# A change to a kernel

A Trainium2 kernel in raw Bass for eight cores. Each change is traced through the code before it is run; then its result is given, and at the end why.

## The inputs

From the reference program:

~~~python
D_MODEL = 1024
BATCH = 1
SEQ = 1024
DEPTH = 1
CHUNK = 64
EPS = 1e-6
SSM_HEADS = 16
SSM_HEAD_DIM = 64
SSM_WIDTH = SSM_HEADS * SSM_HEAD_DIM
SSM_GROUPS = 2
D_STATE = 128
SSM_CONV = 4
XBC_WIDTH = SSM_WIDTH + 2 * SSM_GROUPS * D_STATE
ATTN_HEADS = 16
KV_HEADS = 4
HEAD_DIM = 64
ATTN_WIDTH = ATTN_HEADS * HEAD_DIM
KV_WIDTH = KV_HEADS * HEAD_DIM
WINDOW = 128
WINDOW_CHUNKS = WINDOW // CHUNK
ROPE_DIMS = HEAD_DIM // 4
ROPE_THETA = 500000.0
MIX_WIDTH = SSM_WIDTH + ATTN_WIDTH
IN_WIDTH = SSM_WIDTH + XBC_WIDTH + SSM_HEADS + ATTN_WIDTH + 2 * KV_WIDTH
D_FF = 2816
FFN_CONV = 3
kernel_name = 'hymba_ssd_swa_sink_convglu_block'
_drawn_inputs = setup_inputs
def setup_inputs(seed: int = 0) -> dict:
    key = jax.random.key(seed)
    ks = jax.random.split(key, 20)
    f32 = jnp.float32
    x = jax.random.normal(ks[0], (BATCH, SEQ, D_MODEL), f32)
    offset = jax.random.randint(ks[1], (BATCH, 1), 0, 1024) * CHUNK
    positions = (offset + jnp.arange(SEQ)[None, :]).astype(jnp.int32)
    norm_mix = 1.0 + 0.02 * jax.random.normal(ks[2], (DEPTH, D_MODEL), f32)
    w_in = jax.random.normal(ks[3], (DEPTH, D_MODEL, IN_WIDTH), f32) * D_MODEL ** -0.5
    conv_w = jax.random.normal(ks[4], (DEPTH, SSM_CONV, XBC_WIDTH), f32) * SSM_CONV ** -0.5
    conv_b = 0.02 * jax.random.normal(ks[5], (DEPTH, XBC_WIDTH), f32)
    dt0 = jnp.exp(jax.random.uniform(ks[6], (DEPTH, SSM_HEADS), f32, np.log(1e-3), np.log(1e-1)))
    dt_bias = dt0 + jnp.log(-jnp.expm1(-dt0))
    a_log = jnp.log(jax.random.uniform(ks[7], (DEPTH, SSM_HEADS), f32, 1.0, 16.0))
    d_skip = 1.0 + 0.1 * jax.random.normal(ks[8], (DEPTH, SSM_HEADS), f32)
    ssm_norm = 1.0 + 0.02 * jax.random.normal(ks[9], (DEPTH, SSM_WIDTH), f32)
    q_norm = 1.0 + 0.02 * jax.random.normal(ks[10], (DEPTH, HEAD_DIM), f32)
    k_norm = 1.0 + 0.02 * jax.random.normal(ks[11], (DEPTH, HEAD_DIM), f32)
    sinks = 0.5 * jax.random.normal(ks[12], (DEPTH, ATTN_HEADS), f32)
    w_out = jax.random.normal(ks[13], (DEPTH, MIX_WIDTH, D_MODEL), f32) * MIX_WIDTH ** -0.5
    norm_ffn = 1.0 + 0.02 * jax.random.normal(ks[14], (DEPTH, D_MODEL), f32)
    w_ffn_in = jax.random.normal(ks[15], (DEPTH, D_MODEL, 2 * D_FF), f32) * D_MODEL ** -0.5
    ffn_conv_w = jax.random.normal(ks[16], (DEPTH, FFN_CONV, D_FF), f32) * FFN_CONV ** -0.5
    ffn_conv_b = 0.02 * jax.random.normal(ks[17], (DEPTH, D_FF), f32)
    w_ffn_out = jax.random.normal(ks[18], (DEPTH, D_FF, D_MODEL), f32) * D_FF ** -0.5
    return {'x': x, 'positions': positions, 'norm_mix': norm_mix, 'w_in': w_in,
            'conv_w': conv_w, 'conv_b': conv_b, 'dt_bias': dt_bias, 'a_log': a_log,
            'd_skip': d_skip, 'ssm_norm': ssm_norm, 'q_norm': q_norm, 'k_norm': k_norm,
            'sinks': sinks, 'w_out': w_out, 'norm_ffn': norm_ffn, 'w_ffn_in': w_ffn_in,
            'ffn_conv_w': ffn_conv_w, 'ffn_conv_b': ffn_conv_b, 'w_ffn_out': w_ffn_out}
def setup_inputs(seed=0):
    import zlib
    import numpy as np
    out = dict(_drawn_inputs(seed))
    spreads = {}
    factors = {'norm_mix': 2.829,
     'conv_b': 2.997,
     'ssm_norm': 4.523,
     'q_norm': 8.0,
     'k_norm': 8.0,
     'sinks': 8.0,
     'norm_ffn': 4.507,
     'ffn_conv_b': 6.382,
     'd_skip': 40.526}
    for name, (base, spread) in spreads.items():
        noise = np.random.default_rng([zlib.crc32(name.encode()), seed]).standard_normal(out[name].shape)
        drawn = base * np.exp(spread * noise) if base else spread * noise
        out[name] = __import__('jax').numpy.asarray(drawn.astype(out[name].dtype))
    for name, factor in factors.items():
        out[name] = (out[name] * factor).astype(out[name].dtype)
    return out
~~~

## The kernel

This version passes the check below. Parts that the changes do not touch are left out, as marked.

~~~python
from contextlib import ExitStack
import numpy as np
import concourse.bass as bass
from concourse import mybir
F32 = mybir.dt.float32
F32R = mybir.dt.float32r
I32 = mybir.dt.int32
ACT = mybir.ActivationFunctionType
ALU = mybir.AluOpType
AX = mybir.AxisListType
NCORES = 8
P = 128
L = 1024
# ... lines 14 to 18 left out
SSM_H, SSM_P, SSM_G, STATE, SSM_CONV = 16, 64, 2, 128, 4
SSM_W = SSM_H * SSM_P
Q_H, KV_H, HD, CHUNK = 16, 4, 64, 64
GRP = Q_H // KV_H
ROPE = HD // 4
RH = ROPE // 2
# ... lines 25 to 33 left out
OWN = L // NCORES
HALO = FFN_CONV - 1
NE = OWN + HALO
E0 = L - NE
KEY0 = L - 2 * P
NKEY = L - KEY0
QPAD = 8
NQ, QC0 = OWN + QPAD, L - OWN - QPAD
CC0 = E0 - 4
NC_ = L - CC0
NCH = 256
NCHUNK = L // NCH
PRE_T = KEY0 // P
# ... lines 47 to 66 left out
WINDOWS = [("k", 0), ("k", 1), ("v", 0), ("v", 1), ("C", 0), ("C", 1)] + [("q", n) for n in range(8)]
LATE_WINDOWS = [("z", n) for n in range(8)]
COLUMNS = {"k": (KEY0, NKEY), "v": (KEY0, NKEY), "C": (CC0, NC_), "q": (QC0, NQ), "z": (E0, NE)}
NPAIR = len(WINDOWS) // 2
PAIRS = (WINDOWS + LATE_WINDOWS)[::2]
BLOCKS = [("B", g) for g in range(SSM_G)] + [("x", j) for j in range(NK)]
UNITS = WINDOWS + BLOCKS + LATE_WINDOWS + [("attn", m) for m in range(NK)] + [("ssm", m) for m in range(NK)] + FFN_ORDER
UNIT = {name: n for n, name in enumerate(UNITS)}
NU = len(UNITS)
U_OUT = UNIT["attn", 0]
SPLIT = [UNIT[name] for name in BLOCKS] + [UNIT[name] for name in FFN_ORDER if name[0] != "gate"]
# ... lines 78 to 82 left out
VEC, _n = {}, 0
for _name, _w in (("g_mix", NK), ("g_ffn", NK), ("g_ssm", NK), ("conv_w", NBX * SSM_CONV), ("conv_b", NBX), ("ffn_w", NF * FFN_CONV),
                  ("ffn_b", NF), ("gq", 1), ("gq_pair", 1), ("gk", 1), ("gk_pair", 1), ("dskip", NK), ("valid", NT), ("inv_freq", 1),
                  ("sink", 8), ("sink_halo", 1), ("dt_bias", SSM_H), ("a_log", SSM_H), ("key_mask", CHUNK)):
    VEC[_name] = slice(_n, _n + _w)
# ... lines 88 to 94 stand in the diff
def slot(u):
    return u % EARLY_SLOTS if u < U_OUT else (u - U_OUT + EARLY_SLOTS) % SLOTS
SLOT_COUNT = [sum(slot(v) == slot(u) for v in range(u + 1)) for u in range(NU)]
BEFORE = [max((v for v in range(u) if slot(v) == slot(u)), default=SPLIT[NB - 1] if u >= U_OUT else None) for u in range(NU)]
PRIOR = [max((m for m in range(n) if buf(m) == buf(n)), default=NB - 1 if n >= NB else None) for n in range(len(SPLIT))]
USED = [sum(v not in SPLIT for v in range(u + 1)) for u in range(NU)]
class Chain:
    def __init__(self, eng, sem):
        self.eng, self.sem, self.n = eng, sem, 0
    def link(self, ins, meanwhile=lambda: None):
        ins.then_inc(self.sem, 1)
        self.n += 1
        meanwhile()
        self.eng.wait_ge(self.sem, self.n)
def over(ap, n):
    return ap.unsqueeze(1).to_broadcast([ap.shape[0], n, ap.shape[1]])
def each(ap, n):
    return ap.unsqueeze(2).to_broadcast([ap.shape[0], ap.shape[1], n])
def share(nc, ctx, *groups):
    size = lambda group: sum(-(-int(np.prod(shape[1:])) // 8) * 8 for _, shape, _ in group)
    most, out = max(size(g) for g in groups), {}
    for n, group in enumerate(groups):
        last = n == len(groups) - 1
        with ExitStack() as brief:
# ... lines 119 to 121 left out
            if last and size(group) < most:
                ctx.enter_context(nc.sbuf_tensor(f"rest_of_{group[0][0]}", [P, most - size(group)], F32))
    return out
def build():
# ... lines 126 to 136 left out
    sb = lambda name, shape, dt=F32: ctx.enter_context(nc.sbuf_tensor(name, shape, dt))
    sem = lambda name: ctx.enter_context(nc.semaphore(name))
    vec, cst = sb("vec_sb", [P, NVEC]), sb("cst_sb", [P, NCST])
# ... lines 140 to 147 left out
    qT, kT, vt, xn = (own[n] for n in ("qT", "kT", "vt", "x_ext_sb"))
# ... lines 149 to 161 left out
    t1, t2, t3, t4 = (sb(f"dt_{n}", [P, NT, SSM_H]) for n in range(4))
    dt, dA, wx, ea = sb("dt_sb", [P, NT, SSM_H]), sb("dA", [P, NT, SSM_H]), sb("wx", [P, NT, SSM_H]), sb("ea", [P, SSM_H])
    nacs = sb("nacs", [P, 2, SSM_H])
    ones_r, key_mask = sb("ones_r", [P, P], F32R), sb("key_mask", [P, CHUNK], F32R)
    scan_size = 2 * NT * P + 2 * 4 * NE + 2 * 2 * NE
# ... lines 167 to 178 stand in the diff
                   ("cb", [P, SSM_G, 2, NE], F32), ("S", [P, SSM_W], F32), ("acsD0", [P, 2, NE], F32R), ("acsD1", [P, 2, NE], F32R),
                   ("acsT", [P, NE], F32R)],
                  [("h2", [P, NK, NE], F32), ("gate0", [P, NE], F32), ("gate1", [P, NE], F32), ("ssm_part0", [P, NE], F32),
                   ("ssm_part1", [P, NE], F32), ("cv0", [P, OWN], F32), ("cv1", [P, OWN], F32), ("hidf0", [P, OWN], F32), ("hidf1", [P, OWN], F32)]
                  + [(f"hid{n}", [P, 2, OWN], F32R) for n in range(DOWN_LAG)] + [("o", [P, D], F32), ("h2s", [P, NK, 2, OWN], F32R)]
# ... lines 184 to 190 left out
    kraw, vraw = (before_b[:, n * 2 * NKEY:(n + 1) * 2 * NKEY].rearrange("p (m t) -> p m t", m=2) for n in range(2))
    posi, dtT = S[:, 0:NKEY].bitcast(I32), conv[1]
    wave, ang = (S[:, NKEY:3 * NKEY].rearrange("p (w t) -> p w t", w=2), S[:, 3 * NKEY:])
    spins = cb[:, :, :, :].rearrange("p g t n -> p (g t n)")[:, 0:2 * NKEY].rearrange("p (w t) -> p w t", w=2)
    craw = before_b[:, 4 * NKEY:4 * NKEY + 2 * NC_].rearrange("p (m t) -> p m t", m=2)
    x_sq = [sq.rearrange("p (k t) -> p k t", k=NK) for sq in (flat3(zy)[:, 0:NK * NCH], three["conv"][:, :, :].rearrange("p a b -> p (a b)"))]
    k_wave, q_wave = turns, rest[:, :, 0:NQ]
    first = share(nc, ctx, [("hT", [P, NK, 2, L], F32R)], [("ahead_of_x", [P, (NK - 1) * 2 * L], F32), ("x_first", [P, NK, NCH], F32)],
                  [(f"raw{s}", [P, D], F32) for s in range(EARLY_SLOTS, SLOTS)] + [("w_hi2", [P, D], F32R), ("w_lo2", [P, D], F32R)]
                  + [("mixS", [P, NK, NE], F32), ("zr", [P, NK, NE], F32), ("x_own", [P, NK, NE], F32)])
    hT, mixS, zr, xe = (first[n] for n in ("hT", "mixS", "zr", "x_own"))
    xnT, zr = zr[:, :, :].rearrange("p k t -> p (k t)")[:, 0:D], zr[:, :, :]
    x_first = first["x_first"]
    w_hi, w_lo = w_hi + [first["w_hi2"]], w_lo + [first["w_lo2"]]
# ... lines 205 to 211 stand in the diff
    flat = lambda ap: ap.rearrange("p a b -> p (a b)")
    two = lambda ap, n: ap.rearrange("p (a b) -> p a b", a=2, b=n)
    chunk = lambda i: (i - 1) % NCHUNK
    chunk_cols = lambda i: slice(chunk(i) * NCH, (chunk(i) + 1) * NCH)
    h_chunk = lambda i, part, ks: hT[:, ks, part, chunk_cols(i)]
    h_full = x_sb[:, chunk(0)]
    k_half = [slice(0, NK // 2), slice(NK // 2, NK)]
    x_sums = [pu[:, i % 2, 0:NCH] for i in range(NCHUNK)]
    e_sums = pt[:, 0, 0:NE]
    rs_ps = pt[:, 1, 2 * P:3 * P]
    tiles = flat(pt[:, :, :]).rearrange("p (t c) -> p t c", c=P)
    marks = flat(pa[:, 2:, :]).rearrange("p (n c) -> p n c", c=P)
    heads_out = pa[:, 2, :]
    v_tiles = flat(pu[:, :, :]).rearrange("p (n c) -> p n c", c=P)
    k_sums_ps = pu[:, 1, NCH:NCH + 8]
    q_sums_ps = pu[:, 0, 8 * QPAD:8 * QPAD + 17]
    pair_bank = lambda p: pa[:, p % 4 if p < NPAIR else (p - NPAIR) % 2, :]
    decay_ps = pu[:, 1, 0:2 * NE]
    stat_cols = [slice(16, 17), slice(0, 8), slice(8, 16)]
    sink_of = [vec[:, VEC["sink_halo"]], vec[:, VEC["sink"]], vec[:, VEC["sink"]]]
    nsink_of = [nsink[:, 8:9], nsink[:, 0:8], nsink[:, 0:8]]
    part_q = [QPAD, CHUNK, CHUNK]
    part_at = [0, 8 * QPAD, 8 * QPAD + 8 * CHUNK]
# ... lines 235 to 241 stand in the diff
    x_in = [sem(f"x_in{n}") for n in range(NCHUNK + 1)]
    gain_in, wdt_scaled = sem("gain_in"), sem("wdt_scaled")
    raw_in = [sem(f"raw_in{n}") for n in range(SLOTS)]
    w_hi_done, w_lo_done, used, split_used, taken = (sem(n) for n in ("w_hi_done", "w_lo_done", "used", "split_used", "taken"))
    eps_set, x_squared, x_scaled, x_halved, x_summed, rms_done, rs_done, h_hi, h_lo, h_kept = (
# ... lines 247 to 256 stand in the diff
                         "sums", "r_exp", "acs_done"))
    rest_sums, ones_set = sem("rest_sums"), sem("ones_set")
    s_mm, ntop_done, exp_done, prob_done, prob_turned, probT_done, pv_mm, aT_done = (
        sem(n) for n in ("s_mm", "ntop_done", "exp_done", "prob_done", "prob_turned", "probT_done", "pv_mm", "aT_done"))
    half_done, pre_done, conv_begun, conv_done, silu, turned_x, tile_read, cb_mm, st_mm, st_copied = (
        sem(n) for n in ("half_done", "pre_done", "conv_begun", "conv_done", "silu", "turned_x", "tile_read", "cb_mm", "st_mm", "st_copied"))
    spread_done, decay_mm, seg_done, w_exp, c_exp, W_done, Ce_done, xd_done, y_mm, y_done = (
        sem(n) for n in ("spread_done", "decay_mm", "seg_done", "w_exp", "c_exp", "W_done", "Ce_done", "xd_done", "y_mm", "y_done"))
    z_silu, gated, y_sq, e_added, e_summed, e_rms, e_rs_done, mixS_done = (
        sem(n) for n in ("z_silu", "gated", "y_sq", "e_added", "e_summed", "e_rms", "e_rs_done", "mixS_done"))
    attn_added, xn_done, xn_sq, h2_done, xn_turned, xnT_done = (
        sem(n) for n in ("attn_added", "xn_done", "xn_sq", "h2_done", "xn_turned", "xnT_done"))
    rs_turned, token_rs_done = sem("rs_turned"), sem("token_rs_done")
    h2_hi, h2_lo, value_copied, value_turned = (sem(n) for n in ("h2_hi", "h2_lo", "value_copied", "value_turned"))
    gate_read, cv_begun, cv_done, cv_silu, hidf_done, hid_hi, hid_lo, left_made, o_left, o_right = (
        sem(n) for n in ("gate_read", "cv_begun", "cv_done", "cv_silu", "hidf_done", "hid_hi", "hid_lo", "left_made", "o_left", "o_right"))
    def wait_used(eng, u):
        eng.wait_ge(used, USED[u])
    def wait_raw(eng, u):
        eng.wait_ge(raw_in[slot(u)], 16 * SLOT_COUNT[u])
    def x_dead(eng):
        eng.wait_ge(h_kept, 1)
        eng.wait_ge(h_lo, 2 * NCHUNK)
        eng.wait_ge(x_squared, 2 * NCHUNK)
        eng.wait_ge(dt_mm, NCHUNK)
    with ctx, nc.Block() as block:
        @block.sync
        def _(sp):
            def unit(u):
                if u == U_OUT:
                    sp.wait_ge(split_used, NB)
                    sp.dma_start(xe[:, :, :], xe_d).then_inc(xe_in, 16)
                if BEFORE[u] in SPLIT and slot(u) >= EARLY_SLOTS and u < U_OUT + SLOTS:
                    sp.wait_ge(split_used, NB)
                elif BEFORE[u] in SPLIT:
                    sp.wait_ge(w_lo_done, SPLIT.index(BEFORE[u]) + 1)
                elif BEFORE[u] is not None:
                    wait_used(sp, BEFORE[u])
# ... lines 295 to 300 stand in the diff
                unit(h)
            sp.dma_start(vec[:, NK:], vec_d[:, NK:]).then_inc(vec_in, 16)
            unit(2)
            sp.dma_start(posi[:, :], pos_d).then_inc(pos_in, 16)
# ... lines 305 to 308 left out
            x_chunk(2)
            sp.dma_start(wdt[:, :, :], wdt_d).then_inc(wdt_in, 16)
            sp.dma_start(cst[:, :], cst_d).then_inc(cst_in, 16)
            unit(6)
# ... lines 313 to 318 stand in the diff
                sp.wait_ge((o_left, o_right)[n], 1)
                sp.dma_start(out_d[:, cols], o[:, cols]).then_inc(out_stored, 16)
            sp.wait_ge(out_stored, 32)
        @block.scalar
        def _(act):
# ... lines 324 to 328 left out
            def square_x(i):
                if i >= 2:
                    act.wait_ge(x_summed, i - 1)
                for h in range(2):
                    act.wait_ge(x_in[i + 1 if i else h], 16)
                    src = x_sb[:, chunk(i), k_half[h]] if i else x_first[:, k_half[h]]
                    nc.scalar.activation(x_sq[i % 2][:, k_half[h]], src, ACT.Square).then_inc(x_squared, 1)
# ... lines 336 to 352 left out
            def gained(dst, src, gain, k, sem_):
                nc.scalar.activation(dst[:, k, :], src[:, k, :], ACT.Copy, scale=one(gain, k)).then_inc(sem_, 1)
# ... lines 355 to 364 left out
            def copy_probT(a):
                act.wait_ge(prob_turned, a + 1)
                n = 1 if a == 0 else 8
                nc.scalar.activation(probT[:, 0:n, :], marks[:, 0:n, :], ACT.Copy).then_inc(probT_done, 1)
# ... lines 369 to 381 left out
            def decay_exps(j):
# ... lines 383 to 388 left out
                nc.scalar.activation(Ce[j % 2][:, :, :], two(decay_ps, NE), ACT.Exp).then_inc(c_exp, 1)
            def copy_cb(g):
                act.wait_ge(cb_mm, g + 1)
                nc.scalar.activation(cb[:, g], two(pt[:, 0, 0:2 * NE], NE), ACT.Copy).then_inc(st_copied, 1)
# ... lines 393 to 411 left out
            def copy_value(g):
# ... lines 413 to 415 left out
                nc.scalar.activation(vsb[g % 2][:, 0:WIDTH[g]], pa[:, 2 + g % 2, 0:WIDTH[g]], ACT.Copy).then_inc(value_copied, 1)
            def copy_xnT(h):
                act.wait_ge(xn_turned, NK)
                nc.scalar.activation(xnT[:, h * 512:(h + 1) * 512], pu[:, h, :], ACT.Copy).then_inc(xnT_done, 1)
# ... lines 420 to 432 left out
            nc.scalar.activation(he[:, :, :], x_sb[:, chunk(0), :, NCH - NE:], ACT.Copy).then_inc(h_kept, 1)
# ... lines 434 to 437 left out
            act.wait_ge(taken, 1)
            act.wait_ge(vec_in, 16)
            nc.scalar.activation(ksq[:, :, :], kraw[:, :, :], ACT.Square).then_inc(k_sq, 1)
            for b in range(2 + NK):
# ... lines 442 to 450 left out
                if b == 1:
                    act.wait_ge(v_turned, 1)
                    nc.scalar.activation(vt[:, :, :], flat(pu[:, :, :])[:, 0:3 * KV_H * HD].rearrange("p (r c) -> p r c", r=3), ACT.Copy).then_inc(v_done, 1)
                    act.wait_ge(c_conv, 1)
                    nc.scalar.activation(CT[:, :, :], cconv[:, :, :], ACT.Silu).then_inc(c_silu, 1)
# ... lines 456 to 460 left out
                if b == 3:
                    wait_used(act, UNIT["q", 7])
                    nc.scalar.activation(qsq[:, :], qraw[:, :], ACT.Square).then_inc(q_sq, 1)
                if b in (5, 7, 9):
                    copy_probT((b - 5) // 2)
                if b == 2:
                    act.wait_ge(rest_sums, 1)
                    nc.scalar.activation(t4[:, 0:PRE_T, :], pa[:, 2, 0:PRE_T * SSM_H].rearrange("p (t h) -> p t h", h=SSM_H), ACT.Exp).then_inc(r_exp, 1)
# ... lines 469 to 478 left out
            act.wait_ge(taken, len(PAIRS))
# ... lines 480 to 522 left out
        @block.gpsimd
        def _(pool):
            c = Chain(pool, pool_step)
            def inverse_root(dst, src, n):
                c.link(nc.gpsimd.tensor_tensor(dst, src, power[:, 0:n], ALU.pow))
# ... lines 528 to 536 stand in the diff
                nc.gpsimd.tensor_tensor(acsD[j % 2][0:SPREAD, :, :], over(acsT[0:SPREAD, :].bitcast(F32), 2), each(fold[0:SPREAD, 2 * j:2 * j + 2], NE), ALU.mult).then_inc(spread_done, 1)
            def scan_step(j):
                g = j // (NK // SSM_G)
                pool.wait_ge(c_exp, j + 1)
                nc.gpsimd.tensor_tensor(Ce[j % 2][:, :, :], Ce[j % 2][:, :, :], over(CT[:, g, :], 2), ALU.mult).then_inc(Ce_done, 1)
# ... lines 542 to 551 left out
            c.link(nc.gpsimd.memset(acsT[:, :].bitcast(F32), 0.0))
            for b in range(2 + NK):
                if b == 1:
                    pool.wait_ge(waved, 1)
                    for dst, at, gain in ((k_wave, 0, "gk"), (q_wave, NKEY - NQ, "gq")):
# ... lines 557 to 566 stand in the diff
                    spread_acs(1)
# ... lines 568 to 573 stand in the diff
                if b == 3:
                    pool.wait_ge(q_ms_done, 1)
                    nc.gpsimd.tensor_tensor(q_rs[:, :], q_ms[:, :], power[:, 0:17], ALU.pow).then_inc(q_rs_done, 1)
                if b >= 2:
                    skip(b - 2)
# ... lines 579 to 582 left out
            nc.gpsimd.tensor_tensor(zr[:, 0, :], zr[:, 0, :], zr[:, NK - 1, :], ALU.add).then_inc(e_added, 1)
# ... lines 584 to 587 left out
            nc.gpsimd.tensor_tensor(zr[:, 0, :], zr[:, 0, :], zr[:, NK - 1, :], ALU.add).then_inc(e_added, 1)
        @block.vector
        def _(dve):
# ... lines 591 to 594 left out
            def scale_x():
                dve.wait_ge(gain_in, 16)
                for k in range(NK):
                    if k % 4 == 0:
                        dve.wait_ge(x_in[k // 4], 16)
                    nc.vector.tensor_scalar(x_sb[:, chunk(0), k], x_first[:, k], one("g_mix", k), None, ALU.mult).then_inc(x_scaled, 1)
            def halve_x(i):
# ... lines 602 to 605 left out
                nc.vector.tensor_tensor(sq[:, 0], sq[:, 0], sq[:, 1], ALU.add).then_inc(x_halved, 1)
# ... lines 607 to 618 left out
            def take(p):
                kind, m = PAIRS[p]
                c0, cols = COLUMNS[kind]
                ps, norm = two(pair_bank(p)[:, 0:2 * cols], cols), rs_x[:, c0:c0 + cols]
                wait_used(dve, UNIT[kind, m + 1])
                if p == 0:
                    dve.wait_ge(rs_done, 1)
                if kind == "q":
                    halo = by_block(qraw[:, part_cols(0)], 0)[:, m:m + 2, :]
                    nc.vector.tensor_tensor(halo, ps[:, :, 0:QPAD], over(norm[:, 0:QPAD], 2), ALU.mult)
                    dst = qraw[:, part_at[1]:].rearrange("p (a m c) -> p m a c", a=2, m=8)[:, m:m + 2]
                    norm = norm[:, QPAD:].rearrange("p (a c) -> p a c", c=CHUNK).unsqueeze(1).to_broadcast([P, 2, 2, CHUNK])
                    src = ps[:, :, QPAD:].rearrange("p m (a c) -> p m a c", c=CHUNK)
                else:
                    dst = {"k": kraw, "v": vraw, "C": craw, "z": zr}[kind][:, m:m + 2, :]
                    src, norm = ps, over(norm, 2)
                nc.vector.tensor_tensor(dst, src, norm, ALU.mult).then_inc(taken, 1)
            def wave_angles():
                dve.wait_ge(pos_in, 16)
                c.link(nc.vector.tensor_scalar(ang[:, :], posi[:, :], one("inv_freq"), None, ALU.mult))
                for w, quarter in enumerate((0.0, 0.25)):
                    ins = nc.vector.tensor_scalar(spins[:, w], ang[:, :], float(1 / (2 * np.pi)), quarter, ALU.mult, ALU.add)
                c.link(ins)
                nearest = 1.5 * 2.0 ** 23
                c.link(nc.vector.tensor_scalar(spins[:, :, :], spins[:, :, :], nearest, None, ALU.add))
                c.link(nc.vector.tensor_scalar(spins[:, :, :], spins[:, :, :], nearest, None, ALU.subtract))
                left, src = 2 * np.pi, over(ang[:, :], 2)
                for n in range(4):
                    m, e = np.frexp(left)
                    piece = float(np.ldexp(np.floor(m * 256) / 256, e)) if n < 3 else float(np.float32(left))
                    left -= piece
                    c.link(nc.vector.scalar_tensor_tensor(wave[:, :, :], spins[:, :, :], -piece, src, ALU.mult, ALU.add))
                    src = wave[:, :, :]
# ... lines 652 to 671 stand in the diff
                    b = 2 + NK + g
                    c.link(nc.vector.tensor_scalar(cconv[:, g], craw[:, g, SSM_CONV:SSM_CONV + NE], tap(b, SSM_CONV - 1), one("conv_b", b), ALU.mult, ALU.add))
                    for j in range(SSM_CONV - 2, -1, -1):
                        ins = nc.vector.scalar_tensor_tensor(cconv[:, g], craw[:, g, 1 + j:1 + j + NE], tap(b, j), cconv[:, g], ALU.mult, ALU.add)
                        if j:
                            c.link(ins)
                ins.then_inc(c_conv, 1)
            def tops(a):
                cs = stat_cols[a]
                dve.wait_ge(s_mm, a + 1)
                if a == 0:
                    dve.wait_ge(q_rs_done, 1)
# ... lines 684 to 686 left out
                nc.vector.tensor_tensor(sink_arg[:, cs], sink_of[a], ntop[:, cs], ALU.add).then_inc(ntop_done, 1)
# ... lines 688 to 693 left out
            def heads(a):
                dve.wait_ge(pv_mm, a + 1)
                if a == 0:
                    src, dst = heads_out[:, 0:8 * QPAD].rearrange("p (b q) -> p b q", q=QPAD)[:, :, QPAD - HALO:], aT[:, :, 0:HALO]
                else:
                    src, dst = heads_out.rearrange("p (b q) -> p b q", q=CHUNK), aT[:, :, HALO + (a - 1) * CHUNK:HALO + a * CHUNK]
                nc.vector.tensor_copy(dst, src).then_inc(aT_done, 1)
# ... lines 701 to 705 left out
            def decays_end():
                dve.wait_ge(dt_exp, 1)
                nc.vector.tensor_scalar(t3[:, :, :], t2[:, :, :], 1.0, None, ALU.add).then_inc(dt_one, 1)
# ... lines 709 to 720 left out
            def decay_sums():
                at = PRE_T * SSM_H
# ... lines 723 to 728 left out
                nc.vector.tensor_tensor(acsT[LOW_ROW:SPREAD, :], acs, acsT[0:SSM_H, :].bitcast(F32), ALU.subtract).then_inc(acs_done, 1)
                nc.vector.tensor_copy(wx[:, PRE_T:, :], dt[:, PRE_T:, :])
                c.link(nc.vector.tensor_tensor(wx[:, 0:PRE_T, :], t4[:, 0:PRE_T, :], dt[:, 0:PRE_T, :], ALU.mult))
            def take_half(b, n):
# ... lines 733 to 738 left out
                cols = slice(n * 512, (n + 1) * 512)
                nc.vector.tensor_tensor(pre[:, SSM_CONV - 1 + cols.start:SSM_CONV - 1 + cols.stop], pa[:, n, :], rs_x[:, cols], ALU.mult).then_inc(pre_done, 1)
            def convolve(b):
                dve.wait_ge(conv_begun, b + 1)
                for j in range(SSM_CONV - 2, -1, -1):
                    ins = nc.vector.scalar_tensor_tensor(conv[b % 2][:, :], pre[:, j:j + L], tap(b, j), conv[b % 2][:, :], ALU.mult, ALU.add)
                    if j:
                        c.link(ins)
                ins.then_inc(conv_done, 1)
# ... lines 748 to 753 stand in the diff
                dve.wait_ge(turned_x, j + 3)
                if j >= 2:
                    dve.wait_ge(y_mm, j - 1)
                if j == 0:
                    x_dead(dve)
# ... lines 759 to 761 left out
            def segments(j):
# ... lines 763 to 765 left out
                if j == 0:
                    x_dead(dve)
                for t in range(2):
                    for h in range(2):
                        ins = nc.vector.scalar_tensor_tensor(W[j % 2][:, t, h], decay_ps[:, h * NE:(h + 1) * NE], nacs[:, t, 2 * j + h:2 * j + h + 1],
                                                             caps[t], ALU.add, ALU.min)
# ... lines 772 to 777 left out
            def y_add(j):
                dve.wait_ge(y_mm, j + 1)
                dve.wait_ge(xd_done, j + 1)
                nc.vector.tensor_tensor(yv[:, j, :], pu[:, 0, 0:NE], xd[j % 2][:, :], ALU.add).then_inc(y_done, 1)
# ... lines 782 to 787 left out
            def attn_add(m):
# ... lines 789 to 792 left out
                nc.vector.tensor_tensor(xn[:, m, :], pa[:, m % 4, 0:NE], xe[:, m, :], ALU.add).then_inc(attn_added, 1)
            def ssm_add(m):
                wait_used(dve, UNIT["ssm", m])
                c.link(nc.vector.tensor_tensor(ssm_part[m % 2][:, :], pa[:, m % 4, 0:NE], rs_e[0][:, :], ALU.mult))
                nc.vector.tensor_tensor(xn[:, m, :], ssm_part[m % 2][:, :], xn[:, m, :], ALU.add).then_inc(xn_done, 1)
            def read_gate(f):
                wait_used(dve, UNIT["gate", f])
                if f >= 2:
                    dve.wait_ge(cv_begun, f - 1)
                nc.vector.tensor_tensor(gate_sb[f % 2][:, :], pa[:, f % 2, 0:NE], rs_e[1][:, :], ALU.mult).then_inc(gate_read, 1)
# ... lines 803 to 833 left out
            nc.vector.tensor_tensor(wdt_gained[:, :, :], wdt[:, :, :], each(vec[:, VEC["g_mix"]], 32), ALU.mult).then_inc(wdt_scaled, 1)
# ... lines 835 to 849 left out
            nc.vector.tensor_copy(key_mask[:, :], vec[:, VEC["key_mask"]])
            nc.vector.tensor_scalar(nsink[:, :], vec[:, VEC["sink"].start:VEC["sink_halo"].stop], -1.0, None, ALU.mult)
# ... lines 852 to 854 left out
            for p in range(7, NPAIR):
# ... lines 856 to 858 left out
            nc.vector.tensor_tensor(dtT, flat(pt[:, :, :]), rs_x[:, :], ALU.mult).then_inc(dt_copied, 1)
            for b in range(2 + NK):
                if b == 3:
                    decay_sums()
                take_half(b, 0)
                if b == 1:
# ... lines 865 to 873 stand in the diff
                take_half(b, 1)
                if b in (1, 2):
                    read_b(b - 1)
                if b == 1:
                    decays_end()
                if b == 3:
                    dve.wait_ge(q_ss, 1)
                    nc.vector.tensor_scalar(q_ms[:, :], q_sums_ps, HD * EPS, None, ALU.add).then_inc(q_ms_done, 1)
# ... lines 882 to 955 left out
            for n, (made, done) in enumerate(((left_made, o_left), (split_used, o_right))):
                cols = slice(n * 512, (n + 1) * 512)
                dve.wait_ge(made, len(SPLIT) if n else 1)
                nc.vector.scalar_tensor_tensor(o[:, cols], pu[:, n, :], token_rs[:, :], xnT[:, cols], ALU.mult, ALU.add).then_inc(done, 1)
        @block.tensor
        def _(pe):
            mm, turn = nc.tensor.matmul, nc.tensor.transpose
# ... lines 963 to 970 left out
            def windows(p):
                c0, n = COLUMNS[WINDOWS[2 * p][0]]
                if p >= 4:
                    pe.wait_ge(taken, p - 3)
                for u in (2 * p, 2 * p + 1):
                    project(u, pair_bank(p)[:, u % 2 * n:(u % 2 + 1) * n], lambda k: h_full[:, k, c0 - KEY0:c0 - KEY0 + n], None if u else x_scaled)
            def late_windows(p):
# ... lines 978 to 982 left out
                else:
                    pe.wait_ge(taken, p - 1)
                for n in range(2):
                    project(UNIT["z", m + n], pair_bank(p)[:, n * NE:(n + 1) * NE], lambda k: he[:, k, :])
            def sum_x(i):
# ... lines 988 to 992 left out
                mm(x_sums[i], ones_r[:, :].bitcast(F32), x_sq[i % 2][:, 0], start=True, stop=True).then_inc(x_summed, 1)
            def turn_v():
                pe.wait_ge(taken, 2)
                pe.wait_ge(rms_done, NCHUNK)
                pe.wait_ge(k_ms_done, 1)
                for r in range(3):
                    for m in range(2):
                        ins = turn(v_tiles[:, 2 * r + m, :], vraw[:, m, r * CHUNK:r * CHUNK + P], ident)
                ins.then_inc(v_turned, 1)
            def k_sums():
                pe.wait_ge(cst_in, 16)
                pe.wait_ge(k_sq, 1)
                pe.wait_ge(rms_done, NCHUNK)
                for t in range(2):
                    for m in range(2):
# ... lines 1008 to 1031 stand in the diff
                        mm(q_sums_ps[:, at:at + 5:4], qsq[:, part_at[a] + b * P:part_at[a] + (b + 1) * P], half, start=True, stop=True)
                for m in range(2):
                    for s in range(2):
                        j = 2 * m + s
                        ins = mm(q_sums_ps[32 * j:32 * j + 32, 16:17], qsq[:, 32 * m:32 * m + 32], half[:, s:s + 1], start=True, stop=True)
                ins.then_inc(q_ss, 1)
# ... lines 1038 to 1043 stand in the diff
                    rows = slice(s * HD, (s + 1) * HD)
                    for m in range(2):
                        if a == 0:
                            j = 2 * m + s
                            ins = mm(marks[32 * j:32 * j + 32, 0, :], qT[rows, 32 * m:32 * m + 32], kT[rows, m, 0:P], start=True, stop=True)
                            continue
                        for i in range(2):
                            n = 4 * s + 2 * m + i
                            qs, ks = part_at[a] + (2 * m + i) * P, a * CHUNK
                            ins = mm(marks[:, n, :], qT[rows, qs:qs + P], kT[rows, m, ks:ks + P], start=a == 2 or n % 4 == 0, stop=a == 2)
                    if a == 1:
                        ins = mm(marks[:, 4 * s:4 * s + 4, 0:CHUNK], ones_r[:, :], over(key_mask[:, :], 4), start=False, stop=True)
                ins.then_inc(s_mm, 1)
            def turn_probs(a):
                pe.wait_ge(prob_done, a + 1)
                for n in range(1 if a == 0 else 8):
                    ins = turn(marks[:, n, :], prob_of[a][:, n, :], ident)
                ins.then_inc(prob_turned, 1)
            def values(a):
                pe.wait_ge(probT_done, a + 1)
                for s in range(2):
                    rows = slice(s * HD, (s + 1) * HD)
                    for m in range(2):
# ... lines 1067 to 1071 left out
                        for i in range(2):
                            at = (4 * m + 2 * i) * CHUNK
# ... lines 1074 to 1092 left out
            def sum_decays(part):
                cols = lambda t0, t1: dA[:, t0:t1, :].rearrange("p t h -> p (t h)")
                ps, n = pa[:, 2, :], PRE_T * SSM_H
                if not part:
                    pe.wait_ge(dA_ready, 1)
                    pe.wait_ge(taken, NPAIR)
# ... lines 1099 to 1110 left out
                mm(ps[0:SSM_H, n + P:n + 2 * P], cols(PRE_T, PRE_T + 1), ones, start=False, stop=True).then_inc(sums, 1)
            def block_half(b, n):
# ... lines 1113 to 1117 left out
                else:
                    pe.wait_ge(taken, 5 + n)
# ... lines 1120 to 1147 left out
            def repeat_decays(j):
# ... lines 1149 to 1152 left out
                else:
                    pe.wait_ge(k_done, 1)
                    pe.wait_ge(ones_set, 1)
                mm(decay_ps, ones_r[:, :], flat(acsD[j % 2][:, :, :]), start=True, stop=True).then_inc(decay_mm, 1)
            def scan_out(j):
# ... lines 1158 to 1162 left out
                else:
                    pe.wait_ge(q_ms_done, 1)
# ... lines 1165 to 1171 left out
            def sum_tokens(n):
                pe.wait_ge(e_added, n + 1)
                mm(e_sums, ones, zr[:, 0, :], start=True, stop=True).then_inc(e_summed, 1)
            def attn_out(m):
                if m < 4:
                    pe.wait_ge(aT_done, 3)
                    pe.wait_ge(taken, len(PAIRS) - 1 + min(m, 1))
# ... lines 1179 to 1187 left out
            def turn_token_rs():
                pe.wait_ge(e_rs_done, 2)
                turn(rs_ps, rs_e[1][:, HALO:], ident).then_inc(rs_turned, 1)
            def turn_xn(m):
                pe.wait_ge(xn_done, m + 1)
                turn(pu[:, m // 4, (m % 4) * P:(m % 4 + 1) * P], xn[:, m, HALO:], ident).then_inc(xn_turned, 1)
# ... lines 1194 to 1258 left out
            for p in range(6, NPAIR):
                windows(p)
            pe.wait_ge(h_lo, 2 * NCHUNK)
            for b in range(2 + NK):
# ... lines 1263 to 1268 left out
                    turn_k_rs()
                if b in (2, 3):
                    b_times_c(b - 2)
                if b == 2:
# ... lines 1273 to 1281 stand in the diff
                    turn_probs((b - 5) // 2)
# ... lines 1283 to 1290 stand in the diff
                    turn_block(b - 1)
                if b == 2:
                    sum_decays(1)
                if b >= 3:
# ... lines 1295 to 1299 left out
            late_windows(NPAIR)
            state(6)
            late_windows(NPAIR + 1)
            repeat_decays(7)
            scan_out(6)
            late_windows(NPAIR + 2)
            turn_block(9)
            late_windows(NPAIR + 3)
# ... lines 1308 to 1339 left out
def constants():
    cst = np.zeros((P, NCST), np.float32)
    r = np.arange(P)
    cst[:, CST["ident"]] = np.eye(P)
# ... lines 1344 to 1353 stand in the diff
        cst[:, CST[name]] = np.where(KEY0 + t * P + r[:, None] <= E0 + np.arange(NE)[None, :], BIG, -BIG)
    return cst
def kernel(x, positions, norm_mix, w_in, conv_w, conv_b, dt_bias, a_log, d_skip, ssm_norm, q_norm, k_norm, sinks, w_out,
           norm_ffn, w_ffn_in, ffn_conv_w, ffn_conv_b, w_ffn_out):
    from concourse.bass_utils import run_bass_kernel_spmd
    arr = lambda a: np.asarray(a)
# ... lines 1360 to 1362 left out
    head_cols = np.concatenate([np.arange(h * HD, (h + 1) * HD) for two in q_heads for h in two])
    first_col = {"k": KV0, "v": KV0 + KV_H * HD, "C": XBC0 + SSM_W + SSM_G * STATE, "B": XBC0 + SSM_W, "x": XBC0, "z": 0}
# ... lines 1365 to 1367 left out
    for kind, n in UNITS:
        cols = slice(n * P, (n + 1) * P)
        if kind == "q":
            units.append(by_rows(w_in[:, Q0 + head_cols[cols]]))
# ... lines 1372 to 1386 left out
    w = np.ascontiguousarray(np.stack(units))
    w_dt = np.zeros((P, NK, 32), np.float32)
    w_dt[:, :, :SSM_H] = w_in[:, DT0:DT0 + SSM_H].reshape(NK, P, SSM_H).transpose(1, 0, 2)
    vec = np.zeros((P, NVEC), np.float32)
    by_part = lambda a: arr(a)[0].reshape(-1, P).T
    vec[:, VEC["g_mix"]], vec[:, VEC["g_ffn"]], vec[:, VEC["g_ssm"]] = by_part(norm_mix), by_part(norm_ffn), by_part(ssm_norm)
    blocks = [8, 9, 0, 1, 2, 3, 4, 5, 6, 7, 10, 11]
    cw, cb = arr(conv_w)[0].reshape(SSM_CONV, NBX, P), arr(conv_b)[0].reshape(NBX, P)
    for n, b in enumerate(blocks):
        vec[:, VEC["conv_w"].start + n * SSM_CONV:VEC["conv_w"].start + (n + 1) * SSM_CONV] = cw[:, b].T
        vec[:, VEC["conv_b"].start + n] = cb[b]
    vec[:, VEC["ffn_w"]] = arr(ffn_conv_w)[0].reshape(FFN_CONV, NF, P).transpose(2, 1, 0).reshape(P, NF * FFN_CONV)
    vec[:, VEC["ffn_b"]] = by_part(ffn_conv_b)
    d = np.arange(P) % HD
    partner = np.where(d < RH, d + RH, np.where(d < ROPE, d - RH, d))
    for name, g in (("gq", arr(q_norm)[0]), ("gk", arr(k_norm)[0])):
# ... lines 1403 to 1409 stand in the diff
            for i in range(2):
                vec[:, VEC["sink"].start + 4 * c + 2 * m + i] = s[GRP * (2 * m + c) + 2 * i + r // CHUNK]
    vec[:, VEC["sink_halo"].start] = s[GRP * (r // 32) + r % 32 // QPAD]
    vec[:, VEC["dt_bias"]], vec[:, VEC["a_log"]] = arr(dt_bias)[0][None, :], arr(a_log)[0][None, :]
    cst = constants()
    padded = np.concatenate([np.zeros((L - OWN, D), x.dtype), x])
    pos_padded = np.concatenate([np.zeros(L - OWN, positions.dtype), positions])
    in_maps = []
    for core in range(NCORES):
        xw = padded[core * OWN:core * OWN + L]
        own_vec = vec.copy()
        token = core * OWN - (L - OWN) + np.arange(L)
        own_vec[:, VEC["valid"]] = (token >= 0).astype(np.float32).reshape(NT, P).T
        own_vec[:, VEC["key_mask"]] = -1e28 if core == 0 else 0.0
        in_maps.append({
            "x": np.ascontiguousarray(xw.reshape(NCHUNK, NCH, NK, P).transpose(0, 3, 2, 1)),
            "x_ext": np.ascontiguousarray(xw[E0:].T.reshape(NK, P, NE).transpose(1, 0, 2)),
            "pos": np.ascontiguousarray(np.broadcast_to(pos_padded[core * OWN + KEY0:core * OWN + L], (P, NKEY))),
# ... lines 1428 to 1430 left out
~~~

## The check

Each version is built for the chip and then run in the instruction-level simulator with its race detector on. The run must end, and the outputs must be finite and agree with the reference within bounds. A version can fail by a data race, a semaphore race, a deadlock, NaN or inf, wrong values, a read of memory that it has not written, or a refusal by the build. The simulator fills memory that was never written with NaN and refuses most reads of bytes that still belong to an earlier tile.

## Change 1, to the kernel above

~~~diff
--- before.py
+++ after.py
@@ -88,7 +88,7 @@
     _n += _w
 NVEC = _n
 CST, _n = {}, 0
-for _name, _w in (("ident", P), ("ones", P), ("upto", P), ("after", P), ("pair", P), ("half", 2), ("cap6", NE), ("cap7", NE), ("fold", SSM_H)):
+for _name, _w in (("ident", P), ("ones", P), ("upto", P), ("after", P), ("half", 2), ("cap6", NE), ("cap7", NE), ("fold", SSM_H)):
     CST[_name] = slice(_n, _n + _w)
     _n += _w
 NCST = _n
@@ -167,12 +167,13 @@
     late = share(nc, ctx, [("x_sb", [P, NCHUNK, NK, NCH], F32)],
                  [("free", [P, 3 * NKEY], F32), ("turns", [P, 2, NKEY], F32), ("ksq", [P, 2, NKEY], F32),
                   ("k_wide", [P, 8, HD], F32), ("was_craw", [P, 2, NC_], F32), ("cconv", [P, 2, NE], F32), ("rest_of_scan", [P, scan_size // 4], F32),
-                  ("rest", [P, 2, NKEY], F32), ("qraw", [P, 8 * NQ], F32), ("turned", [P, 2, NKEY], F32), ("qsq", [P, 8 * NQ], F32)],
+                  ("rest", [P, 2, NKEY], F32), ("qraw", [P, 8 * NQ], F32), ("kswap", [P, 2, NKEY], F32), ("qsq", [P, 8 * NQ], F32),
+                  ("qswap", [P, 8 * NQ], F32)],
                  [(f"xall{n}", [P, NT, P], F32) for n in range(2)]
                  + [(f"W{n}", [P, 2, 2, NE], F32) for n in range(2)] + [(f"Ce{n}", [P, 2, NE], F32) for n in range(2)]
                  + [(f"prob{n}", [P, 8, P], F32) for n in range(2)] + [("probT", [P, 8, P], F32), ("aT", [P, 8, NE], F32)])
-    x_sb, aT, probT, turns, ksq, k_wide, cconv, rest, qraw, turned, qsq = (
-        late[n] for n in ("x_sb", "aT", "probT", "turns", "ksq", "k_wide", "cconv", "rest", "qraw", "turned", "qsq"))
+    x_sb, aT, probT, turns, ksq, k_wide, cconv, rest, qraw, kswap, qsq, qswap = (
+        late[n] for n in ("x_sb", "aT", "probT", "turns", "ksq", "k_wide", "cconv", "rest", "qraw", "kswap", "qsq", "qswap"))
     xall, W, Ce, prob = ([late[f"{n}{i}"] for i in range(2)] for n in ("xall", "W", "Ce", "prob"))
     three = share(nc, ctx,
                   [("pre", [P, SSM_CONV - 1 + L], F32), ("conv", [P, 2, L], F32), ("bt", [P, PRE_T, SSM_G, STATE], F32),
@@ -205,7 +206,7 @@
     raw = raw + [first[f"raw{s}"] for s in range(EARLY_SLOTS, SLOTS)]
     psum = lambda name, banks: ctx.enter_context(nc.psum_tensor(name, [P, banks, 512], F32))
     pa, pt, pu = psum("ps_proj", 4), psum("ps_turn", 2), psum("ps_attn", 2)
-    ident, ones, upto, after, pair, half, fold = (cst[:, CST[n]] for n in ("ident", "ones", "upto", "after", "pair", "half", "fold"))
+    ident, ones, upto, after, half, fold = (cst[:, CST[n]] for n in ("ident", "ones", "upto", "after", "half", "fold"))
     caps = [cst[:, CST["cap6"]], cst[:, CST["cap7"]]]
     one = lambda name, n=0: vec[:, VEC[name].start + n:VEC[name].start + n + 1]
     tap = lambda b, j: one("conv_w", b * SSM_CONV + j)
@@ -235,7 +236,6 @@
     part_cols = lambda a: slice(part_at[a], part_at[a] + 8 * part_q[a])
     by_block = lambda ap, a: ap.rearrange("p (b q) -> p b q", q=part_q[a])
     part_wave = lambda a, w: over(q_wave[:, w, a and QPAD + (a - 1) * CHUNK:QPAD + a * CHUNK], 8)
-    pair_ps = [pu[:, 0, 0:8 * QPAD], pa[:, 2, :], pa[:, 3, :]]
     prob_of = [prob[1][:, 0:1, :], prob[0][:, :, :], prob[1][:, :, :]]
     marks_of = [marks[:, 0:1, :], marks, marks]
     vec_in, cst_in, pos_in, wdt_in, xe_in, out_stored = (sem(n) for n in ("vec_in", "cst_in", "pos_in", "wdt_in", "xe_in", "out_stored"))
@@ -247,10 +247,11 @@
         sem(n) for n in ("eps_set", "x_squared", "x_scaled", "x_halved", "x_summed", "rms_done", "rs_done", "h_hi", "h_lo", "h_kept"))
     vector_step, pool_step = sem("vector_step"), sem("pool_step")
     angles, waved = sem("angles"), sem("waved")
-    k_sq, k_perm, k_ss, k_ms_done, k_widened, k_rs_turned, k_cos, k_done = (
-        sem(n) for n in ("k_sq", "k_perm", "k_ss", "k_ms_done", "k_widened", "k_rs_turned", "k_cos", "k_done"))
-    q_sq, q_perm, q_ss, q_ms_done, q_rs_done, q_cos, q_done = (
-        sem(n) for n in ("q_sq", "q_perm", "q_ss", "q_ms_done", "q_rs_done", "q_cos", "q_done"))
+    swaps_clear, k_swapped, k_roped, q_swapped = (sem(n) for n in ("swaps_clear", "k_swapped", "k_roped", "q_swapped"))
+    k_sq, k_ss, k_ms_done, k_widened, k_rs_turned, k_cos, k_done = (
+        sem(n) for n in ("k_sq", "k_ss", "k_ms_done", "k_widened", "k_rs_turned", "k_cos", "k_done"))
+    q_sq, q_ss, q_ms_done, q_rs_done, q_done = (
+        sem(n) for n in ("q_sq", "q_ss", "q_ms_done", "q_rs_done", "q_done"))
     v_turned, v_done, c_conv, c_silu = (sem(n) for n in ("v_turned", "v_done", "c_conv", "c_silu"))
     dt_mm, dt_copied, dt_turned, dt_abs, dt_exp, dt_one, dt_ln, dA_ready, sums, r_exp, acs_done = (
         sem(n) for n in ("dt_mm", "dt_copied", "dt_turned", "dt_abs", "dt_exp", "dt_one", "dt_ln", "dA_ready",
@@ -295,6 +296,10 @@
                 sp.dma_start(raw[slot(u)][:, :], w_d[u]).then_inc(raw_in[slot(u)], 16)
             def x_chunk(i):
                 sp.dma_start(x_sb[:, chunk(i)], x_d[chunk(i)]).then_inc(x_in[i + 1], 16)
+            def swap_halves(dst, src, landed):
+                for head in (0, HD):
+                    for to, at in ((head, head + RH), (head + RH, head)):
+                        sp.dma_start(dst[to:to + RH], src[at:at + RH]).then_inc(landed, 16)
             sp.dma_start(vec[:, 0:NK], vec_d[:, 0:NK]).then_inc(gain_in, 16)
             for h in range(2):
                 sp.dma_start(x_first[:, k_half[h]], x_d[chunk(0), :, k_half[h]]).then_inc(x_in[h], 16)
@@ -313,6 +318,12 @@
             unit(7)
             x_chunk(3)
             for u in range(EARLY_SLOTS, NU):
+                if u == UNIT["z", 0]:
+                    sp.wait_ge(swaps_clear, 2)
+                    sp.wait_ge(taken, 1)
+                    swap_halves(kswap, kraw, k_swapped)
+                    sp.wait_ge(taken, NPAIR)
+                    swap_halves(qswap, qraw, q_swapped)
                 unit(u)
             for n in range(2):
                 cols = slice(n * 512, (n + 1) * 512)
@@ -528,9 +539,19 @@
             def add_squares(ks):
                 for k in ks:
                     c.link(nc.gpsimd.tensor_tensor(zr[:, 0, :], zr[:, 0, :], zr[:, k, :], ALU.add))
-            def q_cosine(a):
+            def k_rope():
+                nc.gpsimd.tensor_tensor(kT[:, :, :], kraw[:, :, :], over(k_wave[:, 1, :], 2), ALU.mult).then_inc(k_cos, 1)
+                pool.wait_ge(k_cos, 1)
+                pool.wait_ge(k_swapped, 64)
+                c.link(nc.gpsimd.tensor_tensor(kswap[:, :, :], kswap[:, :, :], over(k_wave[:, 0, :], 2), ALU.mult))
+                nc.gpsimd.tensor_tensor(kT[:, :, :], kT[:, :, :], kswap[:, :, :], ALU.add).then_inc(k_roped, 1)
+            def q_rope(a):
+                cols = part_cols(a)
                 pool.wait_ge(taken, NPAIR)
-                nc.gpsimd.tensor_tensor(by_block(qT[:, part_cols(a)], a), by_block(qraw[:, part_cols(a)], a), part_wave(a, 1), ALU.mult).then_inc(q_cos, 1)
+                pool.wait_ge(q_swapped, 64)
+                nc.gpsimd.tensor_tensor(by_block(qT[:, cols], a), by_block(qraw[:, cols], a), part_wave(a, 1), ALU.mult)
+                c.link(nc.gpsimd.tensor_tensor(by_block(qswap[:, cols], a), by_block(qswap[:, cols], a), part_wave(a, 0), ALU.mult))
+                nc.gpsimd.tensor_tensor(qT[:, cols], qT[:, cols], qswap[:, cols], ALU.add).then_inc(q_done, 1)
             def spread_acs(j):
                 if j >= 2:
                     pool.wait_ge(decay_mm, j - 1)
@@ -557,10 +578,10 @@
                         nc.gpsimd.tensor_scalar(dst[:, 0], wave[:, 0, at:], one(gain + "_pair"), None, ALU.mult)
                         ins = nc.gpsimd.tensor_scalar(dst[:, 1], wave[:, 1, at:], one(gain), None, ALU.mult)
                     c.link(ins)
-                    nc.gpsimd.tensor_tensor(kT[:, :, :], kraw[:, :, :], over(k_wave[:, 1, :], 2), ALU.mult).then_inc(k_cos, 1)
+                    k_rope()
                 if b == 2:
                     for a in range(3):
-                        q_cosine(a)
+                        q_rope(a)
                 if b == 3:
                     pool.wait_ge(acs_done, 1)
                     spread_acs(0)
@@ -568,6 +589,10 @@
                 if b >= 3:
                     scan_step(b - 3)
                 if b == 0:
+                    x_dead(pool)
+                    nc.gpsimd.memset(kswap[:, :, :], 0.0).then_inc(swaps_clear, 1)
+                    wait_used(pool, UNIT["q", 7])
+                    nc.gpsimd.memset(qswap[:, :], 0.0).then_inc(swaps_clear, 1)
                     pool.wait_ge(k_ms_done, 1)
                     inverse_root(k_rs[:, :], k_ms[:, :], 8)
                     nc.gpsimd.tensor_copy(k_wide[:, :, :], each(k_rs[:, :], HD)).then_inc(k_widened, 1)
@@ -652,20 +677,9 @@
                 c.link(nc.vector.tensor_scalar(wave[:, 1], wave[:, 1], float(np.pi / 2), None, ALU.add))
                 nc.vector.tensor_scalar(wave[:, :, :], wave[:, :, :], 3.1415925, -3.1415925, ALU.min, ALU.max).then_inc(angles, 1)
             def k_finish():
-                dve.wait_ge(k_perm, 1)
-                dve.wait_ge(k_cos, 1)
-                c.link(nc.vector.tensor_tensor(turned[:, :, :], two(pu[:, 1, :], NKEY), over(k_wave[:, 0, :], 2), ALU.mult))
-                c.link(nc.vector.tensor_tensor(kT[:, :, :], kT[:, :, :], turned[:, :, :], ALU.add))
+                dve.wait_ge(k_roped, 1)
                 dve.wait_ge(k_rs_turned, 1)
                 nc.vector.tensor_tensor(kT[:, :, :], kT[:, :, :], two(pu[:, 0, :], NKEY), ALU.mult).then_inc(k_done, 1)
-            def q_finish(a):
-                q, other = qT[:, part_cols(a)], flat(turned[:, :, :])[:, 0:8 * part_q[a]]
-                if a:
-                    dve.wait_ge(q_done, a)
-                dve.wait_ge(q_perm, a + 1)
-                dve.wait_ge(q_cos, a + 1)
-                c.link(nc.vector.tensor_tensor(by_block(other, a), by_block(pair_ps[a], a), part_wave(a, 0), ALU.mult))
-                nc.vector.tensor_tensor(q, q, other, ALU.add).then_inc(q_done, 1)
             def c_convolve():
                 dve.wait_ge(taken, 3)
                 for g in range(SSM_G):
@@ -748,6 +762,7 @@
             def read_b(g):
                 dve.wait_ge(turned_x, g + 1)
                 dve.wait_ge(k_cos, 1)
+                dve.wait_ge(k_swapped, 64)
                 dve.wait_ge(c_conv, 1)
                 nc.vector.tensor_copy(bt[:, :, g, :], tiles[:, 0:PRE_T, :]).then_inc(tile_read, 1)
             def read_x(j):
@@ -865,9 +880,6 @@
                     c_convolve()
                 if b == 2:
                     k_finish()
-                if b == 3:
-                    for a in range(3):
-                        q_finish(a)
                 if b == 0:
                     dve.wait_ge(k_ss, 1)
                     nc.vector.tensor_scalar(k_ms[:, :], k_sums_ps, 1.0 / HD, EPS, ALU.mult, ALU.add).then_inc(k_ms_done, 1)
@@ -1008,24 +1020,17 @@
                         at = t * 4 + m * 2
                         ins = mm(k_sums_ps[:, at:at + 2], ksq[:, m, t * P:(t + 1) * P], half, start=True, stop=True)
                 ins.then_inc(k_ss, 1)
-            def k_pairs():
-                pe.wait_ge(v_done, 1)
-                mm(pu[:, 1, :], pair, flat(kraw[:, :, :]), start=True, stop=True).then_inc(k_perm, 1)
             def turn_k_rs():
                 pe.wait_ge(k_widened, 1)
+                pe.wait_ge(v_done, 1)
                 for t in range(2):
                     for m in range(2):
                         at = t * 4 + m * 2
                         ins = turn(pu[:, 0, m * NKEY + t * P:m * NKEY + (t + 1) * P], flat(k_wide[:, at:at + 2, :]), ident)
                 ins.then_inc(k_rs_turned, 1)
-            def q_pairs(a):
-                pe.wait_ge(taken, NPAIR)
-                pe.wait_ge(k_done, 1)
-                pe.wait_ge(acs_done, 1)
-                mm(pair_ps[a], pair, qraw[:, part_cols(a)], start=True, stop=True).then_inc(q_perm, 1)
             def q_sums():
                 pe.wait_ge(q_sq, 1)
-                pe.wait_ge(q_done, 1)
+                pe.wait_ge(k_done, 1)
                 for a in (1, 2):
                     for b in range(4):
                         at = stat_cols[a].start + b
@@ -1038,6 +1043,7 @@
             def scores(a):
                 if a == 0:
                     pe.wait_ge(q_done, 3)
+                    pe.wait_ge(acs_done, 1)
                 else:
                     pe.wait_ge(aT_done, a)
                 for s in range(2):
@@ -1273,9 +1279,6 @@
                     sum_decays(0)
                 if b >= 4:
                     state(b - 4)
-                if b == 3:
-                    for a in range(3):
-                        q_pairs(a)
                 if b in (4, 6, 8):
                     scores((b - 4) // 2)
                 if b in (5, 7, 9):
@@ -1283,8 +1286,6 @@
                 block_half(b, 1)
                 if b == 0:
                     turn_dt()
-                if b == 1:
-                    k_pairs()
                 if b >= 4:
                     scan_out(b - 4)
                 if b >= 1:
@@ -1344,10 +1345,6 @@
     cst[:, CST["ones"]] = 1.0
     cst[:, CST["upto"]] = r[:, None] <= r[None, :]
     cst[:, CST["after"]] = r[:, None] > r[None, :]
-    d = r % HD
-    first, second = r[d < RH], r[(d >= RH) & (d < ROPE)]
-    cst[first + RH, CST["pair"].start + first] = -1.0
-    cst[second - RH, CST["pair"].start + second] = 1.0
     cst[r, CST["half"].start + r // HD] = 1.0
     cst[r[r % 32 < SSM_H], CST["fold"].start + r[r % 32 < SSM_H] % 32] = 1.0
     for t, name in enumerate(("cap6", "cap7")):
@@ -1403,7 +1400,7 @@
         vec[:, VEC[name].start], vec[:, VEC[name + "_pair"].start] = g[d], g[partner]
     vec[:, VEC["dskip"]] = np.repeat(arr(d_skip)[0].reshape(NK, 2), SSM_P, axis=1).T
     inv_freq = np.float32(THETA) ** (-np.arange(0, ROPE, 2, dtype=np.float32) / np.float32(ROPE))
-    vec[:, VEC["inv_freq"].start] = np.where(d < ROPE, inv_freq[d % RH], 0)
+    vec[:, VEC["inv_freq"].start] = np.where(d < RH, -inv_freq[d % RH], np.where(d < ROPE, inv_freq[d % RH], 0))
     s, r = arr(sinks)[0], np.arange(P)
     for c in range(2):
         for m in range(2):
~~~

### Trace

1. The diff in order.
- `CST` and `constants()`: the `pair` matrix goes, so `NCST` shrinks by 128.
- `late`, second group: `turned` becomes `kswap` [P,2,256], and `qswap` [P,1088] is added.
- `pair_ps` goes.
- Semaphores: `k_perm`, `q_perm`, `q_cos` go; `swaps_clear`, `k_swapped`, `k_roped`, `q_swapped` come.
- SP: `swap_halves`, eight DMAs placed before unit `z0`.
- Pool: `k_rope`, `q_rope`, two memsets in `b == 0`.
- DVE: `k_finish` shortened, `q_finish` removed, one wait added in `read_b`.
- PE: `k_pairs` and `q_pairs` removed; waits moved in `turn_k_rs`, `q_sums`, `scores`.
- Host: `inv_freq` is negative for `d < RH`.

2. Space. NE=130, NQ=136, NC_=134, `scan_size`=2048+1040+520=3608. The second group in floats, rounded to 8: 768+512+512+512+272+264+904+512+1088+512+1088+1088 = 8032. `x_sb` takes 4·8·256 = 8192, so the group maximum does not grow. Offsets: `turns` 768–1280, `rest` 3744–4256, `qraw` 4256–5344, `kswap` 5344–5856, `qsq` 5856–6944, `qswap` 6944–8032.

3. Are the memsets too early for `x_sb`? `chunk(0)` is 3, so `h_full` lies at 6144–8192 and is the moving operand of all windows. `kswap` lies in chunk 2 (4096–6144). Pool first runs `x_dead(pool)`, which covers `h_kept`, `h_lo` 8, `x_squared` 8 and `dt_mm` 4. `qswap` lies in chunk 3, and `wait_used(pool, UNIT["q", 7])` comes before its memset, so the last window matmul is over. Both memsets are ordered.

4. Are the new buffers overwritten too soon by the third group? There, xall 0–2048, W to 3088, Ce to 3616, prob0 to 4640, prob1 to 5664, `probT` to 6688, `aT` to 7728. `kswap` meets prob1 and `probT`; `qswap` meets `aT`; `rest` and `qraw` meet prob0 and prob1. All of those follow `s_mm`, and `scores(0)` waits `q_done` 3, which pool raises after its last read of `qswap`, `q_wave` and `qraw`, and after `q_swapped` 64. `turns` meets xall: DVE writes xall0 after `turned_x` 3, in a `b` past `k_finish` (b=2), and `k_finish` waits `k_roped`, after the last `k_wave` read. Closed, with the exact place of `read_x` left out but bounded by `turn_block`.

5. SP swap. For heads 0 and 64, pairs (0,8), (8,0), (64,72), (72,64) move 8 rows each, four DMAs of 16: 64. Both semaphores are waited only at the full 64, so no partial count among DMAs in flight is used, as the Trainium skill's DMA page requires. The source `kraw` is complete at `taken` 1 (pair 0 writes m 0:2), and `qraw` at `taken` 7. `swaps_clear` 2 needs both memsets. Rows at and above 16 in each head stay at the memset's zero, so nothing unwritten is read.

6. Does SP reach the swap, or is there a cycle? UNIT["z",0] = 14+10 = 24. With eight early slots (units 0 to 7 are loaded explicitly), units 14–21 wait on windows 6–13; units 22 and 23 reuse the slots of 14 and 15 and wait `w_lo_done` 1 and 2. DVE first needs `k_swapped` in `read_b(0)`, b=1, after both `take_half(1, n)`. Those need PE products of block 1, whose split must already be done. Pool waits for it at b=1, after giving `swaps_clear` at b=0, and the memsets need only `x_dead` and window q7, both finished by PE before its block loop. The printed pool loop has no weight splitting. `taken` 7 comes before the block loop on DVE. No cycle is visible.

7. `read_b` writes `bt` over `kraw`. The DMA reads of `kraw` end at `k_swapped` 64, now waited; the pool read ends at `k_cos`. PE's former `kraw` read is gone, and `k_sums` waits `k_sq` for the ACT read.

8. Pool ordering. `k_rope` waits `k_cos` for its own `kT` write, then links the `kswap` product, then adds. In `q_rope` the first product into `qT` has no increment: can the add read it early? The following product is linked. The GPSIMD page says a Pool instruction completes only when all eight cores are done, and each core takes instructions in order; the linked completion therefore covers the earlier one. The add works on the same partitions as well. Closed.

9. PSUM. `turn_k_rs` writes `pu` bank 0, which ACT's v copy read, and now waits `v_done` itself. Its guarding `if` is left out; the old code got the v ordering from `k_pairs` at the end of b=1, which fits a call at b=2. `q_sums` writes bank 0 after `k_done`, the end of DVE's read of `k_rs`; no `pair_ps[0]` reader remains. `repeat_decays(0)` on bank 1 waits `k_done`, which implies `k_rs_turned` and so `v_done`. `scores(0)` writes `pa` bank 2, where DVE read the decay sums; `acs_done` was waited in `q_pairs` and is now in `scores`, and `q_done` 3 implies `taken` 7. DVE gives `acs_done` at b=3 before PE needs it at b=4.

10. `kT` at the hand-over: pool finishes with `k_roped`, then DVE multiplies by the turned scale. DVE no longer touches `qT`. `q_rs_done` and `tops` keep their waits. Pool touches only SBUF, and the DMAs are SBUF to SBUF, so engine limits hold.

11. Values. The old matrix gave −k[d+8] for d<8 and +k[d−8] for 8≤d<16, times sin·g[partner]. The swap gives the same source rows without the sign; a negative `inv_freq` gives sin(−x) = −sin x and leaves cos unchanged. Angle reduction near −67000/2π ≈ −10600 turns is well inside the rounding constant 1.5·2^23. For d≥16 the angle is 0, sine 0, and zero times zero adds nothing. `part_wave(0, 0)` slices 0:8, matching QPAD. In `kernel`, `d` is defined locally before use; in `constants()` the printed later lines use only `r`.

12. Weighing. No fault is found. The riskiest new access is the DMA read of `kraw` against `read_b`, closed by `dve.wait_ge(k_swapped, 64)`; next is the `qswap` memset over live `x_sb`, closed by `wait_used(pool, UNIT["q", 7])`. The remaining doubt sits in left-out lines: the place of `turn_k_rs`, of the splits, and any leftover use of removed names. The forecast is a pass.

Verdict before the run: it passes the check (chance of passing: 85 in 100).

### Result

The version passed the check. It also gave the right result on a Trainium2 chip.

## Why change 1 passed

A near version read memory that it had not written, or went out of bounds:

~~~text
RuntimeError: Attempt to read data for sbuf tensor x_sb (id: 60) accessed memory that's potentially conflicting with
  - qswap (line 121, 
~~~

From that version to this one:

~~~diff
--- before.py
+++ after.py
@@ -592,4 +592,5 @@
                     x_dead(pool)
                     nc.gpsimd.memset(kswap[:, :, :], 0.0).then_inc(swaps_clear, 1)
+                    wait_used(pool, UNIT["q", 7])
                     nc.gpsimd.memset(qswap[:, :], 0.0).then_inc(swaps_clear, 1)
                     pool.wait_ge(k_ms_done, 1)
~~~

The place most easily broken is the memset of `qswap`. The second group of `late` shares its bytes with `x_sb`: `qswap` covers floats 6944 to 8032 per partition, and `x_sb[:, chunk(0)]`, with `chunk(0)` = 3, covers 6144 to 8192. That chunk is `h_full`, which `windows(p)` feeds to PE for every early window, so planes k = 3 to 7 lie partly or wholly under `qswap`.

`x_dead(pool)` waits for `h_kept`, `h_lo`, `x_squared` and `dt_mm`, none of which counts the last window matmul. The line `wait_used(pool, UNIT["q", 7])` does, and q7 is the last of the fourteen windows.

The near version differs only by that line. Its run stopped on a read of `x_sb` that met bytes now owned by `qswap`; the reader is likely a window matmul through `h_full`, since the message names no instruction. `kswap`, at 5344 to 5856, lies in chunk 2, outside `h_full`, so `x_dead` is enough for it.

The deciding rule comes from the code's `share` layout and the printed message: the simulator refused a read of `x_sb` whose bytes conflicted with `qswap`. The result also reports a correct chip run. The near version on a chip: not run.

The trace in hindsight. Step 3 decided it, with the offsets of step 2, which recount to 6944 and 8032. Step 12 names that same wait, though second to the `kraw` read.

Step 6 is false in "both finished by PE before its block loop": `x_dead` also waits for `h_kept` and `x_squared`, which ACT raises. The no-cycle finding does not fall with it, as ACT's `h_kept` copy stands before its own block loop.

Left-out lines carried parts of steps 4 (place of `read_x`), 6 (eight early slots, inferred; the weight splits) and 9 (the `if` before `turn_k_rs`, the branch in `repeat_decays`). The pass settles that no deadlock or leftover removed name is met in the simulator.

To carry over. When a new buffer is placed over a dying one through `share`, work out its offsets and check that the wait before its first write counts the last reader of exactly those bytes; a helper such as `x_dead` may omit one reader.
